# A change to a kernel

A Trainium2 kernel in Tile for eight cores. Each change is traced through the code before it is run; then its result is given, and at the end why.

## The inputs

From the reference program:

~~~python
D_MODEL = 1024
BATCH = 1
SEQ = 1024
DEPTH = 1
CHUNK = 64
Q_BLOCK = 128
SB_HEADS = 8
SB_HEAD_DIM = 64
SB_WIDTH = SB_HEADS * SB_HEAD_DIM
HG_HEADS = 4
HG_HEAD_DIM = 128
HG_WIDTH = HG_HEADS * HG_HEAD_DIM
N_BRANCH = 2
D_FF = 4 * D_MODEL
IN_COLS = 3 * SB_WIDTH + 4 * HG_WIDTH + N_BRANCH * D_MODEL
EPS = 1e-6
kernel_name = "hybrid_stickbreak_hgrn2_gated_merge"
_drawn_inputs = setup_float32
def setup_float32(seed: int = 0) -> dict:
    key = jax.random.key(0)
    ks = jax.random.split(key, 14)
    f32 = jnp.float32
    def nrm(k, shape, fan_in):
        return jax.random.normal(k, shape, f32) * (fan_in ** -0.5)
    return {
        "x": jax.random.normal(ks[0], (BATCH, SEQ, D_MODEL), f32),
        "norm1_g": 1.0 + 0.05 * jax.random.normal(ks[1], (DEPTH, D_MODEL), f32),
        "w_in": nrm(ks[2], (DEPTH, D_MODEL, IN_COLS), D_MODEL),
        "b_gate": 0.05 * jax.random.normal(ks[3], (DEPTH, N_BRANCH * D_MODEL), f32),
        "lb_logits": 0.5 * jax.random.normal(ks[4], (DEPTH + 1, HG_WIDTH), f32),
        "hg_norm_g": 1.0 + 0.05 * jax.random.normal(ks[5], (DEPTH, HG_WIDTH), f32),
        "w_o_sb": nrm(ks[6], (DEPTH, SB_WIDTH, D_MODEL), SB_WIDTH),
        "w_o_hg": nrm(ks[7], (DEPTH, HG_WIDTH, D_MODEL), HG_WIDTH),
        "w_out": nrm(ks[8], (DEPTH, D_MODEL, D_MODEL), D_MODEL),
        "norm2_g": 1.0 + 0.05 * jax.random.normal(ks[9], (DEPTH, D_MODEL), f32),
        "w_ff1": nrm(ks[10], (DEPTH, D_MODEL, D_FF), D_MODEL),
        "w_ff2": nrm(ks[11], (DEPTH, D_FF, D_MODEL), D_FF),
        "final_g": 1.0 + 0.05 * jax.random.normal(ks[12], (D_MODEL,), f32),
    }
def setup_float32(seed=0):
    import zlib
    import numpy as np
    out = dict(_drawn_inputs(seed))
    spreads = {}
    factors = {'b_gate': 6.422, 'lb_logits': 2.921, 'hg_norm_g': 3.533}
    for name, (base, spread) in spreads.items():
        noise = np.random.default_rng([zlib.crc32(name.encode()), seed]).standard_normal(out[name].shape)
        drawn = base * np.exp(spread * noise) if base else spread * noise
        out[name] = __import__('jax').numpy.asarray(drawn.astype(out[name].dtype))
    for name, factor in factors.items():
        out[name] = (out[name] * factor).astype(out[name].dtype)
    return out
def setup_inputs():
    return {k: jnp.asarray(v).astype(jnp.bfloat16) for k, v in setup_float32(0).items()}
~~~

## The kernel

This version passes the check below.

~~~python
from concourse import mybir
import concourse.bass as bass
from concourse.libnrt import get_dma_mask_from_physical, logical_to_physical_core_id
from concourse.replica_groups import CoreAddress
from concourse.masks import make_identity, make_upper_triangular, make_lower_triangular
BF = mybir.dt.bfloat16
F = mybir.dt.float32
AF = mybir.ActivationFunctionType
ALU = mybir.AluOpType
EPS = 1e-6
GROUPS = [list(range(8))]
NEG = -30000.0
CLAMP = 80.0
BIG = 1.0e30
def input_shard_spec():
    return {"x": (None, ("core_a", "core_b", "hbm"), None)}
def kernel(tc, ins, outs):
    nc = tc.nc
    out = outs[0]
    x = ins["x"]
    w_in = ins["w_in"][0]
    pid = nc.partition_id()
    half = pid % 2
    hp = (pid // 2) * 2
    hd = pid // 2
    def sync_dep(later, earlier):
        tc.add_manual_dep(later.ins, earlier.ins.name, mybir.DependencyInfo(mybir.DependencyClass.Sync, mybir.DependencyReason.DATA), reason="pace")
    def order_dep(later, earlier):
        tc.add_manual_dep(later.ins, earlier.ins.name, mybir.DependencyInfo(mybir.DependencyClass.NoSync, mybir.DependencyReason.DATA), reason="order")
    import contextlib
    es = contextlib.ExitStack()
    per = es.enter_context(tc.sbuf_pool(name="per", bufs=1))
    psum = es.enter_context(tc.psum_pool(name="psum", bufs=1))
    def mm_bank(dt=F, n=512):
        return psum.tile([128, n], dt, tag="mm", bufs=2, name="mmb")
    def z_bank():
        return psum.tile([128, 512], F, tag="z", bufs=4, name="zb")
    W1 = per.tile([128, 8, 4096], BF, tag="W1", name="W1")
    WOS = per.tile([128, 4, 1024], BF, tag="WOS", name="WOS")
    WOH = per.tile([128, 4, 1024], BF, tag="WOH", name="WOH")
    WOUT = per.tile([128, 8, 1024], BF, name="WOUT")
    ident = per.tile([128, 128], BF, name="ident")
    ones = per.tile([128, 128], BF, name="ones")
    prmT = per.tile([128, 32], F, name="prmT")
    xT = per.tile([128, 8, 128], BF, name="xT")
    gT_all = per.tile([128, 2, 8, 128], BF, name="gT_all")
    oR = per.tile([128, 2, 4, 128], BF, name="oR")
    epst = per.tile([128, 1], F, name="epst")
    ph1 = tc.sbuf_pool(name="ph1", bufs=1)
    p1 = ph1.__enter__()
    apool = tc.sbuf_pool(name="att", bufs=1)
    ap = apool.__enter__()
    earlyA = tc.sbuf_pool(name="earlyA", bufs=1, side="right")
    pa = earlyA.__enter__()
    earlyB = tc.sbuf_pool(name="earlyB", bufs=1, side="right")
    pe = earlyB.__enter__()
    xnT = pa.tile([128, 8, 8, 128], BF, name="xnT")
    orecv = per.tile([128, 2, 8, 128], BF, name="orecv")
    st_all = per.tile([128, 8, 128], BF, name="st_all")
    ccm = tc.collective(replica_groups=GROUPS, shared_outs=[xnT[:], gT_all[:], orecv[:], st_all[:]], sems=6)
    cc = ccm.__enter__()
    nc.scalar.preload_act_table_set("natural_log_exp_and_others")
    xo = pa.tile([128, 1024], BF, name="xo")
    nc.sync.dma_start(out=xo[:], in_=x[0])
    prm = pa.tile([16, 128], BF, name="prm")
    nc.scalar.dma_start(out=prm[0:8, :], in_=ins["norm1_g"][0].rearrange("(a b) -> a b", b=128))
    nc.scalar.dma_start(out=prm[8:16, :], in_=ins["norm2_g"][0].rearrange("(a b) -> a b", b=128))
    wv3 = w_in.rearrange("(c p) f -> p c f", p=128)
    whi = pa.tile([128, 8, 128], BF, name="whi")
    wh = [pe.tile([128, 8, 128], BF, name="wh%d" % n) for n in range(3)] + [whi]
    wsb = pa.tile([128, 8, 192], BF, name="wsb")
    wg = pa.tile([128, 8, 2, 128], BF, name="wg")
    def load_wh(n):
        off = (1536, 2560, 3072, 2048)[n]
        return nc.sync.dma_start(out=wh[n][:], in_=wv3[:, :, bass.ds(hd * 128 + off, 128)])
    def load_sb(n):
        return nc.sync.dma_start(out=wsb[:, :, n * 64:(n + 1) * 64], in_=wv3[:, :, bass.ds(pid * 64 + n * 512, 64)])
    load_sb(0)
    load_sb(1)
    load_wh(0)
    load_sb(2)
    make_identity(nc, ident[:])
    nc.vector.memset(ones[:], 1.0)
    nc.vector.memset(epst[:], EPS)
    pp = mm_bank(BF, 1024)
    nc.tensor.transpose(pp[:, 0:16], prm[:], ident[0:16, 0:16])
    nc.vector.tensor_copy(prmT[:, 0:16], pp[:, 0:16])
    g1T = prmT[:, 0:8]
    g2T = prmT[:, 8:16]
    xnm = pa.tile([128, 8, 128], BF, name="xnm")
    ss = p1.tile([128, 1], F, name="ss")
    nc.scalar.activation(xnm[:].rearrange("p c f -> p (c f)"), xo[:], AF.Square, accum_out=ss[:])
    rs = p1.tile([128, 1], F, name="rs")
    nc.scalar.activation(rs[:], ss[:], AF.Ln, scale=1.0 / 1024, bias=epst[:])
    nc.scalar.activation(rs[:], rs[:], AF.Exp, scale=-0.5)
    xn = pa.tile([128, 1024], BF, name="xn")
    nc.vector.tensor_scalar(xn[:], xo[:], rs[:], None, op0=ALU.mult)
    pt = mm_bank(BF, 1024)
    for c in range(8):
        nc.tensor.transpose(pt[:, c * 128:(c + 1) * 128], xn[:, c * 128:(c + 1) * 128], ident[:])
    for q in range(2):
        cs = slice(q * 4, q * 4 + 4)
        ev = nc.vector.tensor_tensor(xnm[:, cs, :], pt[:].rearrange("p (c f) -> p c f", f=128)[:, cs, :],
                                g1T[:, cs].unsqueeze(2).to_broadcast([128, 4, 128]), op=ALU.mult)
        inc = cc.remote_dma_broadcast_einops(xnT[:, cs, :, :], xnm[:, cs, :], remote_sem=cc.sems[q], repeat="R p c f -> S p c R f")
    loads = [load_wh(1), load_wh(2), load_wh(3)]
    sync_dep(loads[0], ev)
    for n in range(2):
        loads.append(nc.sync.dma_start(out=wg[:, :, n, :], in_=wv3[:, :, bass.ds(pid * 128 + 3584 + n * 1024, 128)]))
    prm2 = pa.tile([16, 128], BF, name="prm2")
    nc.vector.memset(prm2[:], 0.0)
    nc.gpsimd.dma_start(out=prm2[0:2, :], in_=ins["lb_logits"][:, bass.ds(hd * 128, 128)])
    nc.gpsimd.dma_start(out=prm2[2:4, :], in_=ins["b_gate"][0].rearrange("(a b) -> a b", b=1024)[:, bass.ds(pid * 128, 128)])
    nc.gpsimd.dma_start(out=prm2[4:5, :], in_=ins["hg_norm_g"][0:1, bass.ds(hd * 128, 128)])
    nc.gpsimd.dma_start(out=prm2[8:16, :], in_=ins["final_g"].rearrange("(a b) -> a b", b=128))
    pp = mm_bank(BF, 1024)
    nc.tensor.transpose(pp[:, 0:16], prm2[:], ident[0:16, 0:16])
    nc.vector.tensor_copy(prmT[:, 16:32], pp[:, 0:16])
    lbd = p1.tile([128, 1], F, name="lbd")
    nc.vector.tensor_tensor(lbd[:], prmT[:, 16:17], prmT[:, 17:18], op=ALU.subtract)
    for q in range(2):
        cc.wait_inc(cc.sems[q], inc, acquire=[xnT[:, q * 4:q * 4 + 4, :, :]])
    pt2 = mm_bank(BF, 1024)
    for c in range(8):
        nc.tensor.transpose(pt2[:, c * 128:(c + 1) * 128], xo[:, c * 128:(c + 1) * 128], ident[:])
    nc.scalar.copy(xT[:].rearrange("p c f -> p (c f)"), pt2[:])
    ut = p1.tile([128, 128], BF, name="ut")
    make_upper_triangular(nc, ut[:], val=1.0, diag=False)
    negtri = p1.tile([128, 128], BF, name="negtri")
    make_lower_triangular(nc, negtri[:], val=-1.0, diag=True)
    negm = p1.tile([128, 128], BF, name="negm")
    make_lower_triangular(nc, negm[:], val=NEG, diag=True)
    negones = p1.tile([128, 128], BF, name="negones")
    nc.vector.memset(negones[:], -1.0)
    mb = p1.tile([128, 128], BF, name="mb")
    nc.gpsimd.memset(mb[:], 1.0)
    mb3 = mb[:].rearrange("p (n w) -> p n w", w=8)
    nc.gpsimd.affine_select(out=mb3, in_=mb3, pattern=[[-8, 16], [0, 8]], compare_op=ALU.is_ge, fill=0.0, base=0, channel_multiplier=1)
    nc.gpsimd.affine_select(out=mb3, in_=mb3, pattern=[[8, 16], [1, 8]], compare_op=ALU.is_ge, fill=0.0, base=0, channel_multiplier=-1)
    m8 = p1.tile([128, 128], BF, name="m8")
    nc.gpsimd.memset(m8[:], 0.0)
    m83 = m8[:].rearrange("p (n w) -> p n w", w=16)
    nc.gpsimd.memset(m83[:, :, 8:16], 1.0)
    nc.gpsimd.affine_select(out=m83, in_=m83, pattern=[[-16, 8], [0, 16]], compare_op=ALU.is_ge, fill=0.0, base=0, channel_multiplier=1)
    nc.gpsimd.affine_select(out=m83, in_=m83, pattern=[[16, 8], [0, 16]], compare_op=ALU.is_ge, fill=0.0, base=7, channel_multiplier=-1)
    par = p1.tile([128, 8], F, name="par")
    nc.gpsimd.memset(par[:], 0.0)
    nc.gpsimd.memset(par[:].rearrange("p (a b) -> p a b", b=2)[:, :, 1:2], 1.0)
    flO = p1.tile([128, 1], F, name="flO")
    nc.vector.tensor_copy(flO[:], par[:, bass.ds(pid, 1)])
    flE = p1.tile([128, 1], F, name="flE")
    nc.vector.tensor_scalar(flE[:], flO[:], -1.0, 1.0, op0=ALU.mult, op1=ALU.add)
    def load(dst, src, depth=4):
        d = nc.sync.dma_start(out=dst, in_=src)
        sync_dep(d, loads[-depth])
        loads.append(d)
    def stream(dst, src, piece):
        n = dst.shape[1]
        for a in range(0, n, piece):
            load(dst[:, a:a + piece, :], src[a * 128:(a + piece) * 128, :].rearrange("(a p) f -> p a f", p=128))
    stream(WOS, ins["w_o_sb"][0], 1)
    stream(WOH, ins["w_o_hg"][0], 1)
    stream(WOUT, ins["w_out"][0], 1)
    for a in range(8):
        for hh in range(4):
            load(W1[:, a, hh * 1024:(hh + 1) * 1024], ins["w_ff1"][0, a * 128:(a + 1) * 128, hh * 1024:(hh + 1) * 1024])
    xnf = xnT[:].rearrange("p c a f -> p c (a f)")
    QT = p1.tile([128, 1024], BF, name="QT")
    KT = p1.tile([128, 1024], BF, name="KT")
    nc.vector.memset(KT[64:128, :], 0.0)
    def proj_qk(hh):
        b = mm_bank()
        for c in range(8):
            nc.tensor.matmul(b[:], lhsT=wsb[:, c, 0:128], rhs=xnf[:, c, hh * 512:(hh + 1) * 512], start=(c == 0), stop=(c == 7))
        nc.scalar.activation(QT[:, hh * 512:(hh + 1) * 512], b[:], AF.Copy, scale=0.125)
        nc.vector.tensor_copy(KT[0:64, hh * 512:(hh + 1) * 512], b[64:128, :])
    proj_qk(1)
    osend = p1.tile([128, 2, 8, 128], BF, name="osend")
    nc.vector.memset(osend[:, 0], 0.0)
    incs, exps, pres = [], [None], []
    Sz = [[p1.tile([128, 512], BF, name="Sx%d%d" % (g, j)) for j in range(2)] for g in range(2)]
    for g in range(2):
        for j in range(2):
            nc.vector.memset(Sz[g][j][:], 0.0)
    Ss = [Sz[0][0], Sz[1][0]]
    gsend = p1.tile([128, 2, 8, 128], BF, name="gsend")
    units = [(i, g) for i in range(7, -1, -1) for g in (1, 0) if i < 4 * (g + 1)]
    def pre():
        i, g = units[len(pres)]
        lo = max(0, i * 128 - g * 512)
        r = slice(lo, 512)
        qs = slice(g * 512 + lo, g * 512 + 512)
        z = z_bank()
        nc.tensor.matmul(z[:, r], lhsT=KT[:, i * 128:(i + 1) * 128], rhs=QT[:, qs], start=True, stop=True)
        e = ap.tile([128, 512], F, tag="ze", bufs=2, name="e")
        nc.scalar.activation(e[:, r], z[:, r], AF.Exp)
        exps[0] = nc.scalar.activation(e[:, r], e[:, r], AF.Ln, bias=1.0)
        sp = ap.tile([128, 512], BF, tag="sp", bufs=4, name="sp")
        nc.vector.scalar_tensor_tensor(sp[:, r], e[:, r], 80.0, z[:, r], op0=ALU.min, op1=ALU.max)
        if i * 128 >= g * 512:
            nc.vector.tensor_tensor(sp[:, lo:lo + 128], sp[:, lo:lo + 128], ut[:], op=ALU.mult)
        pres.append((z, sp))
    for _ in range(4):
        pre()
    xh = pe.tile([128, 8, 4, 128], BF, name="xh")
    for q in range(4):
        cs = slice(q * 2, q * 2 + 2)
        nc.vector.tensor_copy(xh[:, cs, :, :], xnT[:, cs, bass.ds(half * 4, 4), :])
    xhf = xh[:].rearrange("p c a f -> p c (a f)")
    lb = p1.tile([128, 1], F, name="lb")
    omlb = p1.tile([128, 1], F, name="omlb")
    romlb = p1.tile([128, 1], F, name="romlb")
    rlb = p1.tile([128, 1], F, name="rlb")
    for t_, r_, sc_ in ((lb, rlb, -1.0), (omlb, romlb, 1.0)):
        nc.scalar.activation(r_[:], lbd[:], AF.Exp, scale=sc_)
        nc.vector.tensor_scalar(r_[:], r_[:], 1.0, None, op0=ALU.add)
        nc.vector.reciprocal(t_[:], r_[:])
    def proj_h(n):
        b = mm_bank()
        for c in range(8):
            nc.tensor.matmul(b[:], lhsT=wh[n][:, c, :], rhs=xhf[:, c, :], start=(c == 0), stop=(c == 7))
        return b
    def expo(b, scale, name):
        t = pe.tile([128, 512], F, tag="sg", bufs=3, name=name)
        nc.scalar.activation(t[:], b[:], AF.Exp, scale=scale)
        return t
    pf = proj_h(0)
    sf = expo(pf, -1.0, "sf")
    nc.vector.tensor_scalar(sf[:], sf[:], 1.0, None, op0=ALU.add)
    nc.vector.reciprocal(sf[:], sf[:])
    lf = pe.tile([128, 512], F, name="lf")
    nc.scalar.activation(lf[:], sf[:], AF.Ln, scale=omlb[:], bias=lb[:])
    Bx = p1.tile([128, 513], F, name="Bx")
    nc.gpsimd.memset(Bx[:, 0:1], 0.0)
    nc.vector.tensor_tensor_scan(Bx[:, 1:513], ones[:, 0:1].to_broadcast([128, 512]), lf[:], 0.0, op0=ALU.mult, op1=ALU.add)
    B = Bx[:, 1:513]
    sk = expo(pf, 1.0, "sk")
    kT = p1.tile([128, 512], BF, name="kT")
    nc.vector.tensor_scalar(sk[:], sk[:], 1.0, romlb[:], op0=ALU.add, op1=ALU.mult)
    nc.vector.reciprocal(sk[:], sk[:])
    nc.vector.tensor_copy(kT[:], sk[:])
    pq = proj_h(1)
    sq_ = expo(pq, -1.0, "sq_")
    nc.vector.tensor_scalar(sq_[:], sq_[:], 1.0, None, op0=ALU.add)
    nc.vector.reciprocal(sq_[:], sq_[:])
    qT = p1.tile([128, 512], BF, name="qT")
    nc.vector.tensor_tensor(qT[:], pq[:], sq_[:], op=ALU.mult)
    vp = p1.tile([128, 8, 128], BF, name="vp")
    b = mm_bank()
    for tb in (7, 6, 5, 4, 3, 2, 1, 0):
        for c in range(8):
            nc.tensor.matmul(b[:, tb * 64:(tb + 1) * 64], lhsT=xnT[:, c, tb, :], rhs=wsb[:, c, 128:192], start=(tb == 7 and c == 0), stop=(c == 7), skip_group_check=True)
    b3 = b[:].rearrange("p (a f) -> p a f", f=64)
    nc.vector.tensor_scalar(vp[:, :, 0:64], b3, flE[:], None, op0=ALU.mult)
    nc.vector.tensor_scalar(vp[:, :, 64:128], b3, flO[:], None, op0=ALU.mult)
    proj_qk(0)
    iv = p1.tile([128, 4, 128], BF, name="iv")
    b = mm_bank()
    for tb in range(4):
        for c in range(8):
            last_proj = nc.tensor.matmul(b[:, tb * 128:(tb + 1) * 128], lhsT=xh[:, c, tb, :], rhs=whi[:, c, :], start=(tb == 0 and c == 0), stop=(c == 7), skip_group_check=True)
    nc.vector.tensor_copy(iv[:].rearrange("p a f -> p (a f)"), b[:])
    pg = proj_h(2)
    sg_ = expo(pg, -1.0, "sg_")
    nc.vector.tensor_scalar(sg_[:], sg_[:], 1.0, None, op0=ALU.add)
    nc.vector.reciprocal(sg_[:], sg_[:])
    ggT = p1.tile([128, 512], BF, name="ggT")
    nc.vector.scalar_tensor_tensor(ggT[:], pg[:], prmT[:, 20:21], sg_[:], op0=ALU.mult, op1=ALU.mult)
    earlyB.__exit__(None, None, None)
    wk = tc.sbuf_pool(name="wk", bufs=1, reuse_waits="tile")
    wp = wk.__enter__()
    def hgrn():
        sT = p1.tile([128, 4, 128], BF, name="sT")
        def expmul(args, src, name, clamp=None, scale=1.0):
            E = wp.tile([128, 512], BF, tag="E", bufs=3, name="E")
            nc.scalar.activation(E[:], args, AF.Exp, scale=scale)
            o = wp.tile([128, 512], BF, tag=name, name=name)
            nc.vector.tensor_tensor(o[:], E[:], src[:], op=ALU.mult)
            return o
        Bv = B.rearrange("p (n w) -> p n w", w=128)
        D = wp.tile([128, 512], F, tag="D", bufs=3, name="D")
        nc.gpsimd.tensor_tensor(D[:].rearrange("p (n w) -> p n w", w=128), Bv, Bv[:, :, 127:128].to_broadcast([128, 4, 128]), op=ALU.subtract)
        ki = expmul(D[:], kT, "ki", scale=-1.0)
        D = wp.tile([128, 512], F, tag="D", bufs=3, name="D")
        st = Bx[:, 0:512].rearrange("p (n w) -> p n w", w=128)[:, :, 0:1]
        nc.vector.tensor_tensor(D[:].rearrange("p (n w) -> p n w", w=128), Bv, st.to_broadcast([128, 4, 128]), op=ALU.subtract)
        qi = expmul(D[:], qT, "qi")
        qG = expmul(B, qT, "qG")
        dec = p1.tile([128, 4], F, name="dec")
        nc.scalar.activation(dec[:], D[:].rearrange("p (n w) -> p n w", w=128)[:, :, 127], AF.Exp)
        yield
        pk = mm_bank(BF, 1024)
        for c in range(4):
            nc.tensor.transpose(pk[:, c * 128:(c + 1) * 128], ki[:, c * 128:(c + 1) * 128], ident[:])
        kd = p1.tile([128, 512], BF, name="kd")
        nc.scalar.copy(kd[:], pk[:, 0:512])
        pkv = mm_bank()
        for c in range(4):
            nc.tensor.matmul(pkv[:, c * 128:(c + 1) * 128], lhsT=kd[:, c * 128:(c + 1) * 128], rhs=iv[:, c, :], start=(c == 0), stop=True, skip_group_check=True)
        S = p1.tile([128, 4, 128], F, name="S")
        Sb = p1.tile([128, 4, 128], BF, name="Sb")
        nc.vector.tensor_copy(S[:, 0, :], pkv[:, 0:128])
        for c in range(1, 4):
            nc.vector.scalar_tensor_tensor(S[:, c, :], S[:, c - 1, :], dec[:, c:c + 1], pkv[:, c * 128:(c + 1) * 128], op0=ALU.mult, op1=ALU.add)
        nc.vector.tensor_copy(Sb[:], S[:])
        inc = cc.remote_dma_broadcast_einops(st_all[:], Sb[:, 3, :], remote_sem=cc.sems[2], repeat="R p f -> S p R f")
        cc.wait_inc(cc.sems[2], inc, acquire=[st_all[:]])
        Sin = p1.tile([128, 128], BF, name="Sin")
        nc.vector.tensor_scalar(Sin[:], st_all[:, bass.ds(hp, 1), :].rearrange("p a f -> p (a f)"), flO[:], None, op0=ALU.mult)
        yield
        Xs = []
        for h in (64, 32, 16, 8):
            w = 2 * h
            n = 512 // w
            D = wp.tile([128, 512], F, tag="D", bufs=3, name="D")
            Bv = B.rearrange("p (n w) -> p n w", w=w)
            (nc.gpsimd if h in (32, 8) else nc.vector).tensor_tensor(D[:].rearrange("p (n w) -> p n w", w=w), Bv, Bv[:, :, h - 1:h].to_broadcast([128, n, w]), op=ALU.subtract)
            E = wp.tile([128, 512], BF, tag="E", bufs=3, name="E")
            Dv = D[:].rearrange("p (n w) -> p n w", w=w)
            Ew = E[:].rearrange("p (n w) -> p n w", w=w)
            nc.scalar.activation(Ew[:, :, 0:h], Dv[:, :, 0:h], AF.Exp, scale=-1.0)
            nc.scalar.activation(Ew[:, :, h:w], Dv[:, :, h:w], AF.Exp)
            X = wp.tile([128, 512], BF, tag="X%d" % h, name="X")
            Xv = X[:].rearrange("p (n w) -> p n w", w=w)
            Ev = E[:].rearrange("p (n w) -> p n w", w=w)
            nc.vector.tensor_tensor(Xv[:, :, 0:h], Ev[:, :, 0:h], kT[:].rearrange("p (n w) -> p n w", w=w)[:, :, 0:h], op=ALU.mult)
            nc.vector.tensor_tensor(Xv[:, :, h:w], Ev[:, :, h:w], qT[:].rearrange("p (n w) -> p n w", w=w)[:, :, h:w], op=ALU.mult)
            Xs.append(X)
            if h == 32:
                yield
        yield
        Bv = B.rearrange("p (n w) -> p n w", w=8)
        D = wp.tile([128, 512], F, tag="D", bufs=3, name="D")
        nc.vector.tensor_tensor(D[:].rearrange("p (n w) -> p n w", w=8), Bv, Bv[:, :, 3:4].to_broadcast([128, 64, 8]), op=ALU.subtract)
        nc.vector.tensor_scalar(D[:], D[:], CLAMP, -CLAMP, op0=ALU.min, op1=ALU.max)
        qb = expmul(D[:], qT, "qb")
        kb = expmul(D[:], kT, "kb", scale=-1.0)
        yield
        pb = mm_bank()
        for c in range(4):
            cs = slice(c * 128, (c + 1) * 128)
            nc.tensor.matmul(pb[:, cs], lhsT=kb[:, cs], rhs=qb[:, cs], start=(c == 0), stop=True, skip_group_check=True)
        t1 = wp.tile([128, 512], F, tag="D", bufs=3, name="t1")
        nc.vector.tensor_scalar(t1[:], pb[:], BIG, -BIG, op0=ALU.min, op1=ALU.max)
        t1b = wp.tile([128, 4, 128], BF, tag="E", bufs=3, name="t1b")
        nc.vector.tensor_tensor(t1b[:], t1[:].rearrange("p (c f) -> p c f", f=128), mb[:].unsqueeze(1).to_broadcast([128, 4, 128]), op=ALU.mult)
        p8 = mm_bank()
        for c in range(4):
            cs = slice(c * 128, (c + 1) * 128)
            nc.tensor.matmul(p8[:, cs], lhsT=Xs[3][:, cs], rhs=Xs[3][:, cs], start=(c == 0), stop=True, skip_group_check=True)
        t8 = wp.tile([128, 4, 128], BF, tag="E", bufs=3, name="t8")
        nc.vector.tensor_tensor(t8[:], p8[:].rearrange("p (c f) -> p c f", f=128), m8[:].unsqueeze(1).to_broadcast([128, 4, 128]), op=ALU.mult)
        nc.vector.tensor_tensor(sT[:], t1b[:], t8[:], op=ALU.add)
        yield
        for X, h in zip(Xs[:3], (64, 32, 16)):
            pl = mm_bank()
            for c in range(4):
                cs = slice(c * 128, (c + 1) * 128)
                nc.tensor.matmul(pl[:, cs], lhsT=X[:, cs], rhs=X[:, cs], start=(c == 0), stop=True, skip_group_check=True)
            plv = pl[:].rearrange("p (c f) -> p c f", f=128)
            for j in range(64 // h):
                s0 = j * 2 * h
                nc.vector.tensor_copy(sT[s0:s0 + h, :, s0 + h:s0 + 2 * h], plv[s0:s0 + h, :, s0 + h:s0 + 2 * h])
        yield
        po = mm_bank()
        for c in range(4):
            cs = slice(c * 128, (c + 1) * 128)
            nc.tensor.matmul(po[:, cs], lhsT=iv[:, c, :], rhs=sT[:, c, :], start=(c == 0), stop=False, skip_group_check=True)
            if c > 0:
                nc.tensor.matmul(po[:, cs], lhsT=Sb[:, c - 1, :], rhs=qi[:, cs], start=False, stop=False, skip_group_check=True)
        nc.tensor.matmul(po[:], lhsT=Sin[:], rhs=qG[:], start=False, stop=True, skip_group_check=True)
        osq = wp.tile([128, 512], BF, tag="E", bufs=3, name="osq")
        nc.scalar.activation(osq[:], po[:], AF.Square)
        pn = mm_bank()
        nc.tensor.matmul(pn[:], lhsT=ones[:], rhs=osq[:], start=True, stop=True)
        orr = wp.tile([128, 512], F, tag="D", bufs=3, name="orr")
        nc.scalar.activation(orr[:], pn[:], AF.Ln, scale=1.0 / 128, bias=epst[:])
        nc.scalar.activation(orr[:], orr[:], AF.Exp, scale=-0.5)
        og = wp.tile([128, 512], F, tag="D", bufs=3, name="og")
        nc.vector.tensor_tensor(og[:], orr[:], ggT[:], op=ALU.mult)
        nc.vector.tensor_tensor(osend[:, 0, bass.ds(half * 4, 4), :], po[:].rearrange("p (c f) -> p c f", f=128), og[:].rearrange("p (c f) -> p c f", f=128), op=ALU.mult)
        inc_o = cc.remote_dma_broadcast_einops(orecv[:, 0], osend[:, 0], remote_sem=cc.sems[4], rearrange="R p S f -> S p R f")
        incs.append(inc_o)
        yield
    oT = [None, psum.tile([128, 512], F, tag="oT1", name="oT")]
    def attn():
        for u, (i, g) in enumerate(units):
            z, sp = pres[u]
            if oT[g] is None:
                oT[g] = psum.tile([128, 512], F, tag="oT0", name="oT")
            lo = max(0, i * 128 - g * 512)
            diag = i * 128 >= g * 512
            r = slice(lo, 512)
            nc.tensor.matmul(z[:, r], lhsT=negtri[:], rhs=sp[:, r], start=False, stop=False, skip_group_check=True)
            first = i == 4 * g + 3
            if diag:
                nc.tensor.matmul(z[:, lo:lo + 128], lhsT=ident[:], rhs=negm[:], start=False, stop=first, skip_group_check=True)
            if not first:
                lo2 = lo + 128 if diag else 0
                nc.tensor.matmul(z[:, lo2:512], lhsT=negones[:], rhs=Ss[g][:, lo2:512], start=False, stop=True, skip_group_check=True)
            wt = ap.tile([128, 512], BF, tag="wt", bufs=2, name="wt")
            exps[0] = nc.scalar.activation(wt[:, r], z[:, r], AF.Exp)
            if i > 0:
                sn = Sz[g][1] if Ss[g] is Sz[g][0] else Sz[g][0]
                nc.vector.tensor_tensor(sn[:, r], Ss[g][:, r], sp[:, r], op=ALU.add)
                Ss[g] = sn
            nc.tensor.matmul(oT[g][:, r], lhsT=vp[:, i, :], rhs=wt[:, r], start=first, stop=(i == 0), skip_group_check=True)
            if len(pres) < len(units):
                pre()
            yield
    def gate(n, hh):
        b = psum.tile([128, 512], F, tag="oT0", name="gb")
        for c in range(8):
            m_ = nc.tensor.matmul(b[:], lhsT=wg[:, c, n, :], rhs=xnf[:, c, hh * 512:(hh + 1) * 512], start=(c == 0), stop=(c == 7))
            order_dep(m_, last_proj)
        nc.scalar.activation(gsend[:, n, hh * 4:hh * 4 + 4, :], b[:].rearrange("p (c f) -> p c f", f=128), AF.Identity, bias=prmT[:, 18 + n:19 + n])
    def gates():
        for n in range(2):
            for hh in range(2):
                gate(n, hh)
                if n == 1 and hh == 1:
                    incs.append(cc.remote_dma_broadcast_einops(gT_all[:], gsend[:], remote_sem=cc.sems[3], rearrange="R p n S f -> S p n R f"))
                yield
    gens = {"u": attn(), "h": hgrn(), "g": gates()}
    for step in "hugugughghuhuhuhuhu":
        next(gens[step])
    for gen in gens.values():
        for _ in gen:
            pass
    earlyA.__exit__(None, None, None)
    pw = es.enter_context(tc.sbuf_pool(name="pw", bufs=1, side="right", reuse_waits="tile"))
    W2a = pw.tile([128, 16, 1024], BF, name="W2a")
    stream(W2a, ins["w_ff2"][0][0:2048], 1)
    for g in range(2):
        nc.vector.tensor_copy(osend[:, 1, g * 4:g * 4 + 4, :], oT[g][:].rearrange("p (c f) -> p c f", f=128))
    inc_o = cc.remote_dma_broadcast_einops(orecv[:, 1], osend[:, 1], remote_sem=cc.sems[5], rearrange="R p S f -> S p R f")
    ov = orecv[:].rearrange("p n (a b) f -> p n a b f", b=2)
    cc.wait_inc(cc.sems[3], incs[0], acquire=[gT_all[:]])
    for n, sem in ((0, 4), (1, 5)):
        cc.wait_inc(cc.sems[sem], inc_o, acquire=[orecv[:, n]])
        nc.vector.tensor_tensor(oR[:, n], ov[:, n, :, 0, :], ov[:, n, :, 1, :], op=ALU.add)
    ccm.__exit__(None, None, None)
    wk.__exit__(None, None, None)
    apool.__exit__(None, None, None)
    ph1.__exit__(None, None, None)
    p2 = es.enter_context(tc.sbuf_pool(name="ph2", bufs=1))
    W2b = p2.tile([128, 16, 1024], BF, name="W2b")
    stream(W2b, ins["w_ff2"][0][2048:4096], 1)
    gS = gT_all
    for n in range(2):
        i_ = nc.scalar.activation(gS[:, n], gT_all[:, n], AF.Sigmoid)
        order_dep(i_, exps[0])
    order_dep(nc.scalar.preload_act_table_set("natural_log_exp_and_others"), i_)
    mT = p2.tile([128, 8, 128], BF, name="mT")
    def wo(W, n, jj, b):
        for j in range(4):
            for k in range(4):
                col = (jj * 4 + j) * 128
                nc.tensor.matmul(b[:, j * 128:(j + 1) * 128], lhsT=W[:, k, col:col + 128], rhs=oR[:, n, k, :], start=(j == 0 and k == 0), stop=(k == 3), skip_group_check=True)
        t = p2.tile([128, 512], BF, tag="mt%d" % n, bufs=2, name="t")
        nc.vector.tensor_tensor(t[:], b[:], gS[:, 1 - n, jj * 4:jj * 4 + 4, :].rearrange("p a f -> p (a f)"), op=ALU.mult)
        return t
    ts = [wo(WOH, 0, jj, z_bank()) for jj in range(2)]
    for jj in range(2):
        t = wo(WOS, 1, jj, z_bank())
        nc.vector.tensor_tensor(mT[:, jj * 4:jj * 4 + 4, :].rearrange("p a f -> p (a f)"), ts[jj][:], t[:], op=ALU.add)
    hT = p2.tile([128, 8, 128], F, name="hT")
    hg = p2.tile([128, 8, 128], BF, name="hg")
    for jj in range(2):
        b = mm_bank()
        for j in range(4):
            for k in range(8):
                col = (jj * 4 + j) * 128
                nc.tensor.matmul(b[:, j * 128:(j + 1) * 128], lhsT=WOUT[:, k, col:col + 128], rhs=mT[:, k, :], start=(j == 0 and k == 0), stop=(k == 7), skip_group_check=True)
        js = slice(jj * 4, jj * 4 + 4)
        nc.vector.tensor_tensor(hT[:, js, :], b[:].rearrange("p (c f) -> p c f", f=128), xT[:, js, :], op=ALU.add)
        nc.vector.tensor_tensor(hg[:, js, :], hT[:, js, :], g2T[:, js].unsqueeze(2).to_broadcast([128, 4, 128]), op=ALU.mult)
    sqh = orecv[:, 0]
    bst = mm_bank()
    for jj in range(2):
        js = slice(jj * 4, jj * 4 + 4)
        nc.scalar.activation(sqh[:, js, :], hT[:, js, :], AF.Square)
    for j in range(8):
        nc.tensor.matmul(bst[:, 0:128], lhsT=ones[:], rhs=sqh[:, j, :], start=(j == 0), stop=(j == 7))
    rb = p2.tile([128, 1, 128], F, name="rb")
    nc.scalar.activation(rb[:, 0, :], bst[:, 0:128], AF.Ln, scale=1.0 / 1024, bias=epst[:])
    nc.scalar.activation(rb[:], rb[:], AF.Exp, scale=-0.5)
    aT = p2.tile([128, 32, 128], BF, name="aT")
    for m4 in range(8):
        b = z_bank()
        for j in range(4):
            for k in range(8):
                col = (m4 * 4 + j) * 128
                nc.tensor.matmul(b[:, j * 128:(j + 1) * 128], lhsT=W1[:, k, col:col + 128], rhs=hg[:, k, :], start=(j == 0 and k == 0), stop=(k == 7), skip_group_check=True)
        r = p2.tile([128, 4, 128], F, tag="rl", bufs=2, name="r")
        nc.vector.scalar_tensor_tensor(r[:], b[:].rearrange("p (c f) -> p c f", f=128), 0.0, rb[:].to_broadcast([128, 4, 128]), op0=ALU.max, op1=ALU.mult)
        nc.scalar.activation(aT[:, m4 * 4:m4 * 4 + 4, :], r[:], AF.Square)
    fin = per.tile([64, 2, 8, 1024], BF, tag="W1", name="fin")
    ccm = tc.collective(replica_groups=GROUPS, shared_outs=[fin[:]], sems=2)
    cc = ccm.__enter__()
    cc.wait_entry_barrier(synchronizes=[fin[:]])
    def gather(hf):
        for arm in tc.SwitchCoreId([mybir.EngineType.Pool, mybir.EngineType.SP], n=128):
            r = arm.logical % 8
            base = arm.logical - r
            dst = logical_to_physical_core_id(base, 0)
            if r:
                peer = CoreAddress.from_physical(dst)
                cc.remote_dma(fin[:, hf, r, :], fin[:, hf, 0, :], remote_sem=cc.sems[hf], pid=peer.pnc, routing_id=peer.rid,
                              dma_engine_mask=get_dma_mask_from_physical(arm.pa.phys, dst))
            else:
                total = sum(bin(get_dma_mask_from_physical(logical_to_physical_core_id(base + k, 0), dst)).count("1") for k in range(1, 8))
                cc.wait_inc(cc.sems[hf], total, acquire=[fin[:, hf]])
                nc.sync.dma_start(out=out[0].rearrange("(r h p) f -> h p r f", h=2, p=64)[hf], in_=fin[:, hf])
    for hf in range(2):
        ts = slice(hf * 64, hf * 64 + 64)
        yT = p2.tile([128, 8, 64], F, tag="yT", bufs=2, name="yT")
        sqy = p2.tile([128, 8, 64], BF, tag="sqy", bufs=2, name="sqy")
        for jj in range(2):
            b = z_bank()
            for j in range(4):
                col = (jj * 4 + j) * 128
                for k in range(32):
                    nc.tensor.matmul(b[:, j * 64:(j + 1) * 64], lhsT=(W2a if k < 16 else W2b)[:, k % 16, col:col + 128], rhs=aT[:, k, ts], start=(j == 0 and k == 0), stop=(k == 31), skip_group_check=True)
            js = slice(jj * 4, jj * 4 + 4)
            nc.vector.tensor_tensor(yT[:, js, :], b[:, 0:256].rearrange("p (c f) -> p c f", f=64), hT[:, js, ts], op=ALU.add)
            nc.scalar.activation(sqy[:, js, :], yT[:, js, :], AF.Square)
        bs = mm_bank()
        for j in range(8):
            nc.tensor.matmul(bs[:, 0:64], lhsT=ones[:], rhs=sqy[:, j, :], start=(j == 0), stop=(j == 7))
        nc.vector.tensor_tensor(yT[:], yT[:], prmT[:, 24:32].unsqueeze(2).to_broadcast([128, 8, 64]), op=ALU.mult)
        ry = p2.tile([128, 1, 64], F, tag="ry", bufs=2, name="ry")
        nc.scalar.activation(ry[:, 0, :], bs[:, 0:64], AF.Ln, scale=1.0 / 1024, bias=epst[:])
        nc.scalar.activation(ry[:], ry[:], AF.Exp, scale=-0.5)
        yo = p2.tile([128, 8, 64], BF, tag="yo", bufs=1, name="yo")
        pt = mm_bank(BF, 1024)
        for jj in range(2):
            js = slice(jj * 4, jj * 4 + 4)
            nc.vector.tensor_tensor(yo[:, js, :], yT[:, js, :], ry[:].to_broadcast([128, 4, 64]), op=ALU.mult)
            for j in range(jj * 4, jj * 4 + 4):
                nc.tensor.transpose(pt[0:64, j * 128:(j + 1) * 128], yo[:, j, :], ident[:])
        nc.scalar.copy(fin[:, hf, 0, 0:512], pt[0:64, 0:512])
        nc.vector.tensor_copy(fin[:, hf, 0, 512:1024], pt[0:64, 512:1024])
        gather(hf)
    ccm.__exit__(None, None, None)
    es.close()
~~~

## The check

Each version is built for the chip and then run in the instruction-level simulator with its race detector on. The run must end, and the outputs must be finite and agree with the reference within bounds. A version can fail by a data race, a semaphore race, a deadlock, NaN or inf, wrong values, a read of memory that it has not written, or a refusal by the build. The simulator fills memory that was never written with NaN and refuses most reads of bytes that still belong to an earlier tile. Tile gives a tile its slot at its first write; tiles of one tag take their slots in the order in which the code first writes them, while other ready work may be reordered; a deadlock over slots is found when the kernel is built. The race detector takes semaphore waits and drains, with what follows from them, as order. Queue order serves between TensorE's matmuls and transposes, except in the row-tile case below; on another engine it does not order a compute instruction's write after an earlier compute instruction's read, whatever the distance. It also counts as data races, when nothing orders them, two engines on one PSUM bank and 32-partition quadrant, reads included; two matmuls from different row tiles of one tiling mode into one bank and quadrant; and two Pool instructions in which different Q7 cores both read or both write the same 16 partitions, the cores being counted from each operand's start partition. A wait on an engine's compute instruction covers its earlier compute instructions. Most reads of SBUF or PSUM bytes last written under another tensor's name are refused, padding included.

## Change 1, to the kernel above

~~~diff
--- before.py
+++ after.py
@@ -202,49 +202,6 @@
         pres.append((z, sp))
     for _ in range(4):
         pre()
-    xh = pe.tile([128, 8, 4, 128], BF, name="xh")
-    for q in range(4):
-        cs = slice(q * 2, q * 2 + 2)
-        nc.vector.tensor_copy(xh[:, cs, :, :], xnT[:, cs, bass.ds(half * 4, 4), :])
-    xhf = xh[:].rearrange("p c a f -> p c (a f)")
-    lb = p1.tile([128, 1], F, name="lb")
-    omlb = p1.tile([128, 1], F, name="omlb")
-    romlb = p1.tile([128, 1], F, name="romlb")
-    rlb = p1.tile([128, 1], F, name="rlb")
-    for t_, r_, sc_ in ((lb, rlb, -1.0), (omlb, romlb, 1.0)):
-        nc.scalar.activation(r_[:], lbd[:], AF.Exp, scale=sc_)
-        nc.vector.tensor_scalar(r_[:], r_[:], 1.0, None, op0=ALU.add)
-        nc.vector.reciprocal(t_[:], r_[:])
-    def proj_h(n):
-        b = mm_bank()
-        for c in range(8):
-            nc.tensor.matmul(b[:], lhsT=wh[n][:, c, :], rhs=xhf[:, c, :], start=(c == 0), stop=(c == 7))
-        return b
-    def expo(b, scale, name):
-        t = pe.tile([128, 512], F, tag="sg", bufs=3, name=name)
-        nc.scalar.activation(t[:], b[:], AF.Exp, scale=scale)
-        return t
-    pf = proj_h(0)
-    sf = expo(pf, -1.0, "sf")
-    nc.vector.tensor_scalar(sf[:], sf[:], 1.0, None, op0=ALU.add)
-    nc.vector.reciprocal(sf[:], sf[:])
-    lf = pe.tile([128, 512], F, name="lf")
-    nc.scalar.activation(lf[:], sf[:], AF.Ln, scale=omlb[:], bias=lb[:])
-    Bx = p1.tile([128, 513], F, name="Bx")
-    nc.gpsimd.memset(Bx[:, 0:1], 0.0)
-    nc.vector.tensor_tensor_scan(Bx[:, 1:513], ones[:, 0:1].to_broadcast([128, 512]), lf[:], 0.0, op0=ALU.mult, op1=ALU.add)
-    B = Bx[:, 1:513]
-    sk = expo(pf, 1.0, "sk")
-    kT = p1.tile([128, 512], BF, name="kT")
-    nc.vector.tensor_scalar(sk[:], sk[:], 1.0, romlb[:], op0=ALU.add, op1=ALU.mult)
-    nc.vector.reciprocal(sk[:], sk[:])
-    nc.vector.tensor_copy(kT[:], sk[:])
-    pq = proj_h(1)
-    sq_ = expo(pq, -1.0, "sq_")
-    nc.vector.tensor_scalar(sq_[:], sq_[:], 1.0, None, op0=ALU.add)
-    nc.vector.reciprocal(sq_[:], sq_[:])
-    qT = p1.tile([128, 512], BF, name="qT")
-    nc.vector.tensor_tensor(qT[:], pq[:], sq_[:], op=ALU.mult)
     vp = p1.tile([128, 8, 128], BF, name="vp")
     b = mm_bank()
     for tb in (7, 6, 5, 4, 3, 2, 1, 0):
@@ -253,23 +210,58 @@
     b3 = b[:].rearrange("p (a f) -> p a f", f=64)
     nc.vector.tensor_scalar(vp[:, :, 0:64], b3, flE[:], None, op0=ALU.mult)
     nc.vector.tensor_scalar(vp[:, :, 64:128], b3, flO[:], None, op0=ALU.mult)
-    proj_qk(0)
+    xh = pe.tile([128, 8, 4, 128], BF, name="xh")
+    for q in range(4):
+        cs = slice(q * 2, q * 2 + 2)
+        nc.vector.tensor_copy(xh[:, cs, :, :], xnT[:, cs, bass.ds(half * 4, 4), :])
+    xhf = xh[:].rearrange("p c a f -> p c (a f)")
+    lb = p1.tile([128, 1], F, name="lb")
+    omlb = p1.tile([128, 1], F, name="omlb")
+    for t_, sc_ in ((lb, -1.0), (omlb, 1.0)):
+        nc.scalar.activation(t_[:], lbd[:], AF.Exp, scale=sc_)
+        nc.vector.tensor_scalar(t_[:], t_[:], 1.0, None, op0=ALU.add)
+        nc.vector.reciprocal(t_[:], t_[:])
+    def proj_h(n):
+        b = mm_bank()
+        for c in range(8):
+            nc.tensor.matmul(b[:], lhsT=wh[n][:, c, :], rhs=xhf[:, c, :], start=(c == 0), stop=(c == 7))
+        xc = pe.tile([128, 512], F, tag="xc", bufs=2, name="xc")
+        nc.vector.tensor_scalar(xc[:], b[:], -CLAMP, None, op0=ALU.max)
+        en = pe.tile([128, 512], F, tag="en", bufs=1, name="en")
+        nc.scalar.activation(en[:], xc[:], AF.Exp, scale=-1.0)
+        sg = pe.tile([128, 512], F, tag="sg", bufs=2, name="sg")
+        nc.scalar.activation(sg[:], en[:], AF.Ln, bias=1.0)
+        nc.scalar.activation(sg[:], sg[:], AF.Exp, scale=-1.0)
+        return xc, en, sg
+    kT = p1.tile([128, 512], BF, name="kT")
+    qT = p1.tile([128, 512], BF, name="qT")
+    ggT = p1.tile([128, 512], BF, name="ggT")
+    Bx = p1.tile([128, 513], F, name="Bx")
+    nc.gpsimd.memset(Bx[:, 0:1], 0.0)
+    B = Bx[:, 1:513]
     iv = p1.tile([128, 4, 128], BF, name="iv")
-    b = mm_bank()
-    for tb in range(4):
-        for c in range(8):
-            last_proj = nc.tensor.matmul(b[:, tb * 128:(tb + 1) * 128], lhsT=xh[:, c, tb, :], rhs=whi[:, c, :], start=(tb == 0 and c == 0), stop=(c == 7), skip_group_check=True)
-    nc.vector.tensor_copy(iv[:].rearrange("p a f -> p (a f)"), b[:])
-    pg = proj_h(2)
-    sg_ = expo(pg, -1.0, "sg_")
-    nc.vector.tensor_scalar(sg_[:], sg_[:], 1.0, None, op0=ALU.add)
-    nc.vector.reciprocal(sg_[:], sg_[:])
-    ggT = p1.tile([128, 512], BF, name="ggT")
-    nc.vector.scalar_tensor_tensor(ggT[:], pg[:], prmT[:, 20:21], sg_[:], op0=ALU.mult, op1=ALU.mult)
-    earlyB.__exit__(None, None, None)
+    def hproj():
+        _, en, sg = proj_h(0)
+        nc.scalar.activation(B, sg[:], AF.Ln, scale=omlb[:], bias=lb[:])
+        nc.vector.scalar_tensor_tensor(kT[:], en[:], omlb[:], sg[:], op0=ALU.mult, op1=ALU.mult)
+        nc.vector.tensor_tensor_scan(Bx[:, 1:513], ones[:, 0:1].to_broadcast([128, 512]), B, 0.0, op0=ALU.mult, op1=ALU.add)
+        yield
+        xc, _, sg = proj_h(1)
+        nc.vector.tensor_tensor(qT[:], xc[:], sg[:], op=ALU.mult)
+        yield
+        b = mm_bank()
+        for tb in range(4):
+            for c in range(8):
+                nc.tensor.matmul(b[:, tb * 128:(tb + 1) * 128], lhsT=xh[:, c, tb, :], rhs=whi[:, c, :], start=(tb == 0 and c == 0), stop=(c == 7), skip_group_check=True)
+        nc.vector.tensor_copy(iv[:].rearrange("p a f -> p (a f)"), b[:])
+        yield
+        xc, _, sg = proj_h(2)
+        nc.vector.scalar_tensor_tensor(ggT[:], xc[:], prmT[:, 20:21], sg[:], op0=ALU.mult, op1=ALU.mult)
+        yield
     wk = tc.sbuf_pool(name="wk", bufs=1, reuse_waits="tile")
-    wp = wk.__enter__()
+    wps = []
     def hgrn():
+        wp = wps[0]
         sT = p1.tile([128, 4, 128], BF, name="sT")
         def expmul(args, src, name, clamp=None, scale=1.0):
             E = wp.tile([128, 512], BF, tag="E", bufs=3, name="E")
@@ -382,12 +374,10 @@
         inc_o = cc.remote_dma_broadcast_einops(orecv[:, 0], osend[:, 0], remote_sem=cc.sems[4], rearrange="R p S f -> S p R f")
         incs.append(inc_o)
         yield
-    oT = [None, psum.tile([128, 512], F, tag="oT1", name="oT")]
+    oT = [psum.tile([128, 512], F, tag="oT%d" % g, name="oT") for g in range(2)]
     def attn():
         for u, (i, g) in enumerate(units):
             z, sp = pres[u]
-            if oT[g] is None:
-                oT[g] = psum.tile([128, 512], F, tag="oT0", name="oT")
             lo = max(0, i * 128 - g * 512)
             diag = i * 128 >= g * 512
             r = slice(lo, 512)
@@ -409,10 +399,9 @@
                 pre()
             yield
     def gate(n, hh):
-        b = psum.tile([128, 512], F, tag="oT0", name="gb")
+        b = mm_bank()
         for c in range(8):
-            m_ = nc.tensor.matmul(b[:], lhsT=wg[:, c, n, :], rhs=xnf[:, c, hh * 512:(hh + 1) * 512], start=(c == 0), stop=(c == 7))
-            order_dep(m_, last_proj)
+            nc.tensor.matmul(b[:], lhsT=wg[:, c, n, :], rhs=xnf[:, c, hh * 512:(hh + 1) * 512], start=(c == 0), stop=(c == 7))
         nc.scalar.activation(gsend[:, n, hh * 4:hh * 4 + 4, :], b[:].rearrange("p (c f) -> p c f", f=128), AF.Identity, bias=prmT[:, 18 + n:19 + n])
     def gates():
         for n in range(2):
@@ -421,9 +410,15 @@
                 if n == 1 and hh == 1:
                     incs.append(cc.remote_dma_broadcast_einops(gT_all[:], gsend[:], remote_sem=cc.sems[3], rearrange="R p n S f -> S p n R f"))
                 yield
-    gens = {"u": attn(), "h": hgrn(), "g": gates()}
-    for step in "hugugughghuhuhuhuhu":
-        next(gens[step])
+    gens = {"p": hproj(), "u": attn(), "h": hgrn(), "g": gates()}
+    for step in "puzpupupuwhuhuguhguhguhugh":
+        if step == "z":
+            proj_qk(0)
+        elif step == "w":
+            earlyB.__exit__(None, None, None)
+            wps.append(wk.__enter__())
+        else:
+            next(gens[step])
     for gen in gens.values():
         for _ in gen:
             pass
~~~

### Trace

1. The diff, hunk by hunk.
 - Hunk 1 removes the block with `xh`, `lb`, `omlb`, `proj_h`, `expo`, `lf`, `Bx`, `kT` and `qT` that stood between the first four `pre()` calls and `vp`.
 - Hunk 2 removes the straight-line `proj_qk(0)` and `last_proj`. It adds `xh`, a smaller `lb`/`omlb` loop, a new `proj_h` with tags `xc` (2), `en` (1), `sg` (2), the generator `hproj()`, and a `wps` list for the late `wk` pool.
 - Hunk 3 allocates both `oT` tiles up front.
 - Hunk 4 moves `gate` from tag `oT0` to `mm_bank()` and drops `order_dep`.
 - Hunk 5 changes the driver to the string `"puzpupupuwhuhuguhguhguhugh"`, with `z` calling `proj_qk(0)` and `w` closing `earlyB` and opening `wk`.

2. SBUF space, in bytes per partition, single elements padded to 32.
 - `per`: 65536 + 8192 + 8192 + 16384 + 256 + 256 + 128 + 2048 + 4096 + 2048 + 32 + 4096 + 2048 = 113312.
 - `ph1`: eight small vectors and `dec` 288; six masks 1536; `QT`, `KT` 4096; `osend` 4096; `Sz` 4096; `gsend` 4096; `vp` 2048; `kT`, `qT`, `ggT` 3072; `Bx` 2080; `iv` 1024; `sT`, `kd`, `S`, `Sb`, `Sin` 5376. Sum 31808.
 - `att`: 4096 + 4096 + 2048 = 10240.
 - `earlyA`: 16384 + 2048 + 256 + 2048 + 3072 + 4096 + 256 + 2048 + 2048 = 32256.
 - `earlyB`: `wh` 6144, `xh` 8192, `xc` 4096, `en` 2048, `sg` 4096 = 24576.
 - Total 212192. The Trainium skill's SBUF page gives about 208 KiB usable, about 212,800 bytes, so about 600 bytes remain. After `w`, `wk` needs E 3072 + D 6144 + nine 1024-byte tags 9216 = 18432, less than the 24576 released. It fits, narrowly.

3. PSUM: `mm` 2 + `z` 4 + `oT0` + `oT1` = 8 banks, all of the eight. `gate` now shares `mm`. Each `mm` tile is consumed by a copy or activation traced right after its matmuls, and no generator holds one across a `yield`. No slot cycle arises here.

4. The schedule against the unit list. `units` runs `i` from 7 down with `g` in (1, 0) where `i < 4 * (g + 1)`. The indices are 0:(7,1), 1:(6,1), 2:(5,1), 3:(4,1), 4:(3,1), 5:(3,0), 6:(2,1), and so on to 11:(0,0), twelve units.
 The four `pre()` calls before the generators use i = 7, 6, 5, 4 with g = 1. Their `lhsT=KT[:, i * 128:(i + 1) * 128]` covers columns 512:1024, and `QT` is read at 512:1024 or a tail of it. `proj_qk(1)` has written both. These four close.

5. The first trips of the driver: `p`, `u`, `z`. Step `p` runs `hproj` to its first yield and touches neither `QT` nor `KT`. Step `u` runs `attn` unit 0, (7,1), and before its `yield` reaches `if len(pres) < len(units): pre()`. At that point `len(pres)` is 4, so `pre()` takes `units[4]` = (3,1).
 The query side is `lo = max(0, 384 - 512) = 0`, `qs = slice(512, 1024)`, written. The key side is `KT[:, 384:512]` on all 128 partitions. Who writes those bytes?

6. The writers of `KT` are `nc.vector.memset(KT[64:128, :], 0.0)` and `nc.vector.tensor_copy(KT[0:64, hh * 512:(hh + 1) * 512], b[64:128, :])`. With `hh = 1` the copy covers 512:1024 only. Columns 384:512 of partitions 0 to 63 come from `hh = 0` alone. The old code called `proj_qk(0)` before the driver; the new one calls it only at `z`, the third step, after that first `u`.

7. Could reordering rescue it? Dependencies follow the traced accesses: the `z` copy into `KT[0:64, 0:512]` is traced after the matmul of unit 4 has read it, so it is a write after a read and must wait for that matmul. The order keeps the read first on every schedule. `KT` is a single-buffered tile with its own tag in `ph1`, and nothing rewrites it from elsewhere.
 The zeros in rows 64:128 do not help: the contraction runs over all 128 partitions, and rows 0:64 of `lhsT` are unwritten. The matmul for z of unit (3,1) therefore reads 64 partitions by 128 columns of memory that holds the NaN fill.
 Consequence: the read itself is of never-written memory.

8. The next trip: `p` then `u` runs unit 1 and calls `pre()` for unit 5, (3,0), after `z`. Its reads, `QT` at 384:512 and `KT` at 384:512, are written by then. So only one unit is mis-ordered.

9. The new gate arithmetic. `xc = max(b, -80)`, `en = exp(-xc)` at most about 5.5e34, finite in fp32; `sg = exp(-ln(1 + en))` is the sigmoid. `kT = en * omlb * sg` equals `(1 - lb)(1 - sigmoid)`, matching the old reciprocal form. `Ln(omlb * sg + lb)` goes to `B`, and the scan then runs in place on identical fp32 addresses, element for element. The values agree in form.

10. Slots of `xc`, `en`, `sg`: `en` has one buffer; `proj_h(1)` writes it after `kT` has read the first. Two buffers serve `xc` and `sg` across three calls, with each user traced in the same step. No cycle appears.

11. Pools and lifetimes. At `w` four `p` steps have been taken, so all `pe` reads are traced before `earlyB` closes. The first `h` comes after `w`, so `wps[0]` exists. `gsend`, `osend` and the semaphores 2 to 5 keep their single increments and waits. `incs[0]` remains the gate broadcast, because `g` finishes its fourth step before the final drain of `hgrn`. These close.

12. Weighing. The space total is tight but fits. The unit-4 read of `KT[0:64, 384:512]` before `proj_qk(0)` is certain on every schedule and comes early in the run. The forecast is a failure as a read of never-written memory; a report of it as NaN on the way is the nearest alternative.

Verdict before the run: it reads memory that it has not written, or goes out of bounds (chance of passing: 3 in 100).

### Result

The version read memory that it had not written, or went out of bounds.

~~~text
concourse.bass_interp.WorkerFailure: Worker process crashed during simulation: 1 (exit code 1), 2 (exit code 1), 3 (exit code 1), 4 (exit code 1), 5 (exit code 1), 6 (exit code 1), 7 (exit code 1), 8 (exit code 1)
Worker 1 raised RuntimeError: Attempt to read data for sbuf tensor KT_288 (id: 44) accessed memory that's partially uninitialized
(The other workers' errors are in this exception's `raised`, and on stderr.)
~~~

## Trying a fix

Steps 5 to 7 found this fault. The message's `KT_288` is the `KT` whose columns 384:512 the first `u` reads, rows 0:64 unwritten before `z`. A repair must trace `proj_qk(0)` first; moving `z` ahead of that `u` suffices and keeps the interleaving.

~~~diff
--- before.py
+++ after.py
@@ -412,5 +412,5 @@
                 yield
     gens = {"p": hproj(), "u": attn(), "h": hgrn(), "g": gates()}
-    for step in "puzpupupuwhuhuguhguhguhugh":
+    for step in "pzupupupuwhuhuguhguhguhugh":
         if step == "z":
             proj_qk(0)
~~~

With `z` second, both halves of `KT` and `QT` are written before any `pre()` that needs them. The step counts stay: four `p`, ten `u`, six `h`, four `g`. No tile is added, so the space total is unchanged, and `proj_qk(0)` drains its `mm` bank within its own step. What remains is a fault that the early stop hid, in the in-place scan, the gates on `mm`, or the late `wk`; none is visible in the code. Chance of passing: 88 in 100.

The patched version passed the check.

The run confirms that tracing `proj_qk(0)` before the first `u` removes the refused read, and that nothing behind it fails the check; the patched version was not run on a chip. The patch cures the fault. It gives up only the place of `proj_qk(0)` behind attention unit 0, and the rest of the interleaving stays. A straight-line call before the driver, as in the passing kernel, is another place to mend.

## Why change 1 failed

The check gives the deciding rule: the simulator refuses most reads of bytes never written, this matmul's among them. Before the change, the straight-line `proj_qk(0)` ahead of the driver protected the lookahead of `attn`.

A chip run (not run) would be harmed: by the code the copy into `KT` comes after the read, so leftover bytes would be multiplied into `z` and reach `sp` and `Ss`.

The trace in hindsight. The cause was reached. Steps 5, 6 and 7 decided it and hold. Step 3 words its reason too widely: several `mm` tiles are read by other Vector instructions than copies, as `b` in `proj_h` is, and `po` is read again after `pn` has been written, so two `mm` tiles are live there, which the two buffers allow. Recounted: 113312 + 31808 + 10240 + 32256 + 24576 = 212192 bytes, about 600 under the about 212,800 usable; eight PSUM banks; twelve units; four `p` before `w`. The doubt in step 12 between a refused read and NaN is settled: the read was refused. The space, slot and arithmetic closings of steps 2, 3, 9 and 10 agree with the pass of the patched version, which differs only in the driver string. Nothing rested on left-out lines.

To carry over. When straight-line producers become steps of an interleaving string, run the string by hand and include the lookahead: a step of `attn` also issues the `pre()` of a unit four ahead, and the writes of the key and query columns which that unit reads must be traced before it.
